# A change to a kernel

A Trainium2 kernel in Tile. Each change is traced through the code before it is run; then its result is given, and at the end why.

## The inputs

From the reference program:

~~~python
D_MODEL = 1024
BATCH = 1
SEQ = 1024
DEPTH = 1
MLSTM_HEADS = 4
MLSTM_HEAD_DIM = D_MODEL // MLSTM_HEADS
MLSTM_WIDTH = MLSTM_HEADS * MLSTM_HEAD_DIM
MLSTM_CONV = 4
MLSTM_CHUNK = 128
ATTN_GROUPS = ((128, 1), (512, 4), (2048, 16))
ATTN_HEADS_PER_GROUP = 8
ATTN_HEAD_DIM = 64
ATTN_N_GROUPS = len(ATTN_GROUPS)
ATTN_HEADS = ATTN_N_GROUPS * ATTN_HEADS_PER_GROUP
ATTN_WIDTH = ATTN_HEADS * ATTN_HEAD_DIM
ATTN_OUT = ATTN_HEADS_PER_GROUP * ATTN_HEAD_DIM
ATTN_BLOCK = 128
N_BUCKETS = 32
MAX_DISTANCE = 2048
D_FF = -(-8 * D_MODEL // (3 * 256)) * 256
EPS = 1e-6
IN_SIZES = (MLSTM_WIDTH, MLSTM_WIDTH, MLSTM_WIDTH, 2 * MLSTM_HEADS, MLSTM_WIDTH,
            ATTN_WIDTH, ATTN_WIDTH, ATTN_WIDTH, 2 * D_MODEL)
IN_WIDTH = sum(IN_SIZES)
kernel_name = "hybrid_mlstm_dilated_swa_gated"
_drawn_inputs = setup_inputs
def setup_inputs(seed: int = 0) -> dict:
    key = jax.random.key(seed)
    ks = jax.random.split(key, 20)
    nrm = lambda k, shape, scale: jax.random.normal(k, shape, jnp.float32) * scale
    x = jax.random.normal(ks[0], (BATCH, SEQ, D_MODEL), jnp.float32)
    norm_mix_g = 1.0 + nrm(ks[1], (DEPTH, D_MODEL), 0.02)
    w_in = nrm(ks[2], (DEPTH, D_MODEL, IN_WIDTH), D_MODEL ** -0.5)
    ig_bias = nrm(ks[3], (DEPTH, MLSTM_HEADS), 0.1)
    fg_bias = jnp.linspace(3.0, 6.0, MLSTM_HEADS, dtype=jnp.float32)[None] + nrm(ks[4], (DEPTH, MLSTM_HEADS), 0.1)
    b_gate_if = jnp.concatenate([ig_bias, fg_bias], axis=-1)
    conv_w = nrm(ks[5], (DEPTH, MLSTM_CONV, 2 * MLSTM_WIDTH), MLSTM_CONV ** -0.5)
    conv_b = nrm(ks[6], (DEPTH, 2 * MLSTM_WIDTH), 0.02)
    mlstm_norm_g = 1.0 + nrm(ks[7], (DEPTH, MLSTM_WIDTH), 0.02)
    w_proj_a = nrm(ks[8], (DEPTH, MLSTM_WIDTH, D_MODEL), MLSTM_WIDTH ** -0.5)
    w_proj_b = nrm(ks[9], (DEPTH, ATTN_OUT, D_MODEL), ATTN_OUT ** -0.5)
    w_out = nrm(ks[10], (DEPTH, D_MODEL, D_MODEL), D_MODEL ** -0.5)
    norm_ffn_g = 1.0 + nrm(ks[11], (DEPTH, D_MODEL), 0.02)
    w_gate = nrm(ks[12], (DEPTH, D_MODEL, D_FF), D_MODEL ** -0.5)
    w_up = nrm(ks[13], (DEPTH, D_MODEL, D_FF), D_MODEL ** -0.5)
    w_down = nrm(ks[14], (DEPTH, D_FF, D_MODEL), D_FF ** -0.5)
    rel_bias = nrm(ks[15], (N_BUCKETS, ATTN_HEADS), 0.5)
    norm_final_g = 1.0 + nrm(ks[16], (D_MODEL,), 0.02)
    return {"x": x, "norm_mix_g": norm_mix_g, "w_in": w_in, "b_gate_if": b_gate_if,
            "conv_w": conv_w, "conv_b": conv_b, "mlstm_norm_g": mlstm_norm_g,
            "w_proj_a": w_proj_a, "w_proj_b": w_proj_b, "w_out": w_out,
            "norm_ffn_g": norm_ffn_g, "w_gate": w_gate, "w_up": w_up, "w_down": w_down,
            "rel_bias": rel_bias, "norm_final_g": norm_final_g}
def setup_inputs(seed=0):
    import zlib
    import numpy as np
    out = dict(_drawn_inputs(seed))
    spreads = {}
    factors = {'norm_mix_g': 4.859,
     'conv_b': 64.0,
     'mlstm_norm_g': 22.676,
     'norm_ffn_g': 10.653,
     'norm_final_g': 23.332}
    for name, (base, spread) in spreads.items():
        noise = np.random.default_rng([zlib.crc32(name.encode()), seed]).standard_normal(out[name].shape)
        drawn = base * np.exp(spread * noise) if base else spread * noise
        out[name] = __import__('jax').numpy.asarray(drawn.astype(out[name].dtype))
    for name, factor in factors.items():
        out[name] = (out[name] * factor).astype(out[name].dtype)
    return out
~~~

## The kernel

This version passes the check below. Parts that the changes do not touch are left out, as marked.

~~~python
import math
from contextlib import ExitStack
import numpy as np
import concourse.bass as bass
import concourse.tile as tile
from concourse import mybir
from concourse._compat import with_exitstack
F32 = mybir.dt.float32
F32R = mybir.dt.float32r
I32 = mybir.dt.int32
AF = mybir.ActivationFunctionType
ALU = mybir.AluOpType
AX = mybir.AxisListType
PSUM = bass.MemoryType.PSUM
DRAM = bass.MemoryType.DRAM
P = 128
S = 1024
D = 1024
NT = S // P
KD = D // P
D_FF = 2816
EPS = 1e-6
NEG = -1e30
C_QM, C_KM, C_VM, C_IF, C_O = 0, 1024, 2048, 3072, 3080
C_QA, C_KA, C_VA, C_GA, C_GB = 4104, 5640, 7176, 8712, 9736
NH = 4
DH = 256
DIL = (1, 4, 8)
def f(ap):
    return ap.bitcast(F32)
@with_exitstack
def layer_kernel(ctx, tc, x, norm_mix_g, w_in, b_gate_if, conv_w, conv_b, mlstm_norm_g,
                 w_proj_a, w_proj_b, w_out, norm_ffn_g, w_gate, w_up, w_down, rel_bias,
                 norm_final_g, cst, oh, out):
    nc = tc.nc
    ACT, DVE, POOL, PE, SP = nc.scalar, nc.vector, nc.gpsimd, nc.tensor, nc.sync
    cp = ctx.enter_context(tc.tile_pool(name="cp", bufs=1))
    sb = ctx.enter_context(tc.tile_pool(name="sb", bufs=1))
    ps = ctx.enter_context(tc.tile_pool(name="ps", bufs=1, space=PSUM))
    dr = ctx.enter_context(tc.tile_pool(name="dr", bufs=1, space=DRAM))
    SBT = dict(raw=2, whi=3, wlo=3, h=16, t=12, sm=2, u=4, e=2, c=6, s=3, pt=2, bias=1, num=1, st=2)
    PST = dict(mm=3, S=2, PT=2, PV=1)
    cnt = [0]
    def T(tag, shape, dt=F32):
        cnt[0] += 1
        return sb.tile(list(shape), dt, tag=tag, bufs=SBT[tag], name=f"{tag}{cnt[0]}")
    def PS(tag, shape=(P, 512)):
        cnt[0] += 1
        return ps.tile(list(shape), F32, tag=tag, bufs=PST[tag], name=f"p{tag}{cnt[0]}")
    def C(name, shape, dt=F32):
        return cp.tile(list(shape), dt, tag=name, name=name)
    def small(n):
        cnt[0] += 1
        return cp.tile([P, n], F32, tag="small", bufs=24, name=f"small{cnt[0]}")
    cs = C("cs", (P, 2, P))
    ident, dneg = cs[:, 0, :], cs[:, 1, :]
    ACT.dma_start(cs, cst[:, 0:2 * P].rearrange("p (a b) -> p a b", b=P))
    x_t = [T("t", (P, D)) for t in range(NT)]
    def load_x(t):
        SP.dma_start(x_t[t], x[t * P:(t + 1) * P, :])
    def param_cols(name, srcs):
        n = sum(k for k, _ in srcs)
        rows, cols = T("s", (n, P)), C(name, (P, n))
        r0 = 0
        for k, src in srcs:
            SP.dma_start(rows[r0:r0 + k, :], src)
            r0 += k
        pp = PS("PV")
        PE.transpose(pp[:, :n], rows, ident[:n, :n])
        DVE.tensor_copy(cols, pp[:, :n])
        return cols
    load_x(0)
    g_mix = param_cols("g_mix", [(8, norm_mix_g.rearrange("(k p) -> k p", p=P))])
    load_x(1)
    def raw_piece(src, r0, nk, c0, ncol, tag="raw"):
        raw = T(tag, (P, nk, ncol))
        with tc.high_priority():
            SP.dma_start(raw, src[r0:r0 + nk * P, c0:c0 + ncol].rearrange("(k p) c -> p k c", p=P))
        return raw
    def split(dh, dl, src):
        with tc.high_priority():
            ACT.activation(dh, src, AF.Copy)
            POOL.tensor_tensor(dl, src, f(dh), op=ALU.subtract)
# ... lines 84 to 86 left out
    def rsqrt(dst, src, tag):
        n = dst.shape[-1]
        seed = C(f"rq_s{tag}", (P, n), I32)
        DVE.tensor_scalar(seed, src.bitcast(I32), -0.5, float(0x5F3759DF), op0=ALU.mult, op1=ALU.add)
        y = seed.bitcast(F32)
        t1 = C(f"rq_t{tag}", (P, n))
        for i in range(3):
            DVE.tensor_tensor(t1, y, y, op=ALU.mult)
            DVE.scalar_tensor_tensor(t1, t1, -0.5, src, op0=ALU.mult, op1=ALU.mult)
            DVE.scalar_tensor_tensor(dst, t1, 1.5, y, op0=ALU.add, op1=ALU.mult)
            y = dst
# ... lines 98 to 100 left out
    def inv_rms(dst, ssq, tag):
        n = dst.shape[-1]
        v, t1 = small(n), small(n)
        ACT.activation(t1, ssq, AF.Sqrt, bias=eps_c, scale=1.0 / D)
        DVE.tensor_scalar(v, ssq, 1.0 / D, EPS, op0=ALU.mult, op1=ALU.add)
        DVE.reciprocal(dst, t1)
        DVE.tensor_tensor(t1, dst, dst, op=ALU.mult)
        DVE.scalar_tensor_tensor(t1, t1, -0.5, v, op0=ALU.mult, op1=ALU.mult)
        DVE.scalar_tensor_tensor(dst, t1, 1.5, dst, op0=ALU.add, op1=ALU.mult)
    def sum_sq(ssq, xt):
        ACT.activation(T("sm", (P, D)), xt, AF.Square, accum_out=ssq)
    def norm_hT(src, dst, gcol, hT, groups, tag):
        t0 = 0
        for gi, n in enumerate(groups):
# ... lines 115 to 118 left out
            for j in range(n):
                DVE.tensor_scalar(dst[t0 + j], src[t0 + j], r[:, j:j + 1], None, op0=ALU.mult)
            per = 4 // n
            for k0 in range(0, KD, per):
                pt = PS(("S", "PV", "PT", "S", "PT")[(k0 // per) % 5], (P, per, n * P))
                for k in range(per):
                    for j in range(n):
                        PE.transpose(pt[:, k, j * P:(j + 1) * P], dst[t0 + j][:, (k0 + k) * P:(k0 + k + 1) * P], ident)
                for k in range(per):
                    kk = k0 + k
                    hi, lo = (h_[:, t0 * P:(t0 + n) * P] for h_ in hT[kk])
                    ACT.activation(hi, pt[:, k, :], AF.Copy, scale=gcol[:, kk:kk + 1])
                    DVE.scalar_tensor_tensor(lo, pt[:, k, :], gcol[:, kk:kk + 1], f(hi), op0=ALU.mult, op1=ALU.subtract)
            t0 += n
    hT = [(T("h", (P, S), F32R), T("h", (P, S), F32R)) for _ in range(KD)]
    norm_hT(x_t, x_t, g_mix, hT, (2, 2, 4), "m")
    x_t = None
    def w_tiles(src, r0, K, c0):
        res = [(T("whi", (P, K, P), F32R), T("wlo", (P, K, P), F32R)) for _ in range(2)]
        for p in range(0, K, 4):
            raw = raw_piece(src, r0 + p * P, 4, c0, 256)
            for m in range(2):
                split(res[m][0][:, p:p + 4, :], res[m][1][:, p:p + 4, :], raw[:, :, m * P:(m + 1) * P])
        return res
    def gemm_w(src, r0, K, c0, mov, evac):
        wt = w_tiles(src, r0, K, c0)
        for m, n in ((m, n) for m in range(2) for n in range(2)):
            wh, wl = wt[m]
            p = PS("mm")
            sl = slice(n * 512, (n + 1) * 512)
            for k in range(K):
                mh, ml = mov[k]
                PE.matmul(p, wh[:, k, :], mh[:, sl], start=(k == 0), stop=False)
                PE.matmul(p, wh[:, k, :], ml[:, sl], start=False, stop=False)
                PE.matmul(p, wl[:, k, :], mh[:, sl], start=False, stop=(k == K - 1))
            evac(m, n, p)
    def gemm_h(src, r0, c0, ncol, K, stat, evac, raws=None, ts=range(NT), tags=(("whi", "wlo"),) * 2, quick=False):
        pieces = []
        for kp in range(0, K, 4):
# ... lines 158 to 176 left out
        def __init__(self, lo_eng):
            self.lo_eng, self.t = lo_eng, {}
        def alloc(self, tag, *names):
            for nme in names:
                for k2 in range(2):
                    self.t[nme, k2] = (T(tag, (P, 2, 512), F32R), T(tag, (P, 2, 512), F32R))
        def put(self, name, k, src):
            hi, lo = (t_[:, k % 2, :] for t_ in self.t[name, k // 2])
            ACT.activation(hi, src, AF.Copy)
            self.lo_eng(name).tensor_tensor(lo, src, f(hi), op=ALU.subtract)
        def get(self, name):
            return [tuple(t_[:, k % 2, :] for t_ in self.t[name, k // 2]) for k in range(4)]
    PRODS = (("P1", "A11", "B11"), ("P7", "S3", "T3"), ("P6", "S2", "T2"), ("P5", "S1", "T1"),
             ("P2", "A12", "B21"), ("P4", "A22", "T4"), ("P3", "S4", "B22"))
    def w7(src, c0, done):
        r0, r1 = raw_piece(src, 0, 4, c0, 256), raw_piece(src, 4 * P, 4, c0, 256)
        a11, a21, a12, a22 = r0[:, :, :P], r0[:, :, P:], r1[:, :, :P], r1[:, :, P:]
        sa, sb_ = T("sm", (P, 2, 4, P)), T("sm", (P, 2, 4, P))
        s1, s2, s3, s4 = sa[:, 0], sa[:, 1], sb_[:, 0], sb_[:, 1]
        DVE.tensor_tensor(s1, a21, a22, op=ALU.add)
        DVE.tensor_tensor(s2, s1, a11, op=ALU.subtract)
        DVE.tensor_tensor(s3, a11, a21, op=ALU.subtract)
        DVE.tensor_tensor(s4, a12, s2, op=ALU.subtract)
        return w_forms(dict(A11=a11, S2=s2, S3=s3, S1=s1, A12=a12, A22=a22, S4=s4),
                       [pr[1] for pr in PRODS if pr[1] not in done])
    def w_forms(full, names):
        ops = {}
        for i in range(0, len(names), 2):
            two = names[i:i + 2]
            wh, wl = (T(tg, (P, len(two), 4, P), F32R) for tg in ("whi", "wlo"))
            for j, nme in enumerate(two):
                split(wh[:, j], wl[:, j], full[nme])
                ops[nme] = (wh[:, j], wl[:, j])
        return ops
    def run_s(ops, name, B, bank, start):
        fa, fb = next(pr[1:] for pr in PRODS if pr[0] == name)
        wh, wl = ops[fa]
        for k in range(4):
            bh, bl = B[fb][k]
            PE.matmul(bank, wh[:, k, :], bh, start=start and k == 0, stop=False, skip_group_check=True)
            PE.matmul(bank, wh[:, k, :], bl, start=False, stop=False, skip_group_check=True)
            PE.matmul(bank, wl[:, k, :], bh, start=False, stop=k == 3, skip_group_check=True)
    def gemm_s_front(src, c0, B, evac, utag):
        raw = T("raw", (P, KD, P))
        SP.dma_start(raw, src[:, c0:c0 + P].rearrange("(k p) c -> p k c", p=P))
        ops = w_forms(dict(A11=raw[:, 0:4, :], A12=raw[:, 4:8, :]), ["A11", "A12"])
        ba, u1 = PS("mm"), T(utag, (P, 512))
        run_s(ops, "P1", B, ba, True)
        ACT.activation(u1, ba, AF.Copy)
        run_s(ops, "P2", B, ba, False)
        evac(0, 0, ba, None)
        return u1
    def gemm_s(src, c0, B, evac, bk=("mm",) * 4, u1=None):
        front = u1 is not None
        ops = w7(src, c0, ("A11", "A12") if front else ())
        ba, bc, u2, u3 = PS(bk[0]), PS(bk[1]), T("u", (P, 512)), T("u", (P, 512))
        if not front:
            run_s(ops, "P1", B, ba, True)
            u1 = T("u", (P, 512))
            with tc.high_priority():
                ACT.activation(u1, ba, AF.Copy)
        run_s(ops, "P7", B, bc, True)
        run_s(ops, "P6", B, ba, front)
        with tc.high_priority():
            if front:
                DVE.tensor_tensor(u2, u1, ba, op=ALU.add)
            else:
                ACT.activation(u2, ba, AF.Copy)
            DVE.tensor_tensor(u3, u2, bc, op=ALU.add)
        bd = PS(bk[2])
        run_s(ops, "P5", B, bd, True)
        evac(1, 1, bd, u3)
        if not front:
            bx = PS(bk[3])
            run_s(ops, "P2", B, bx, True)
            evac(0, 0, bx, u1)
        run_s(ops, "P4", B, bc, False)
        evac(1, 0, bc, u2)
        run_s(ops, "P3", B, bd, False)
        evac(0, 1, bd, u2)
    def natural(t):
        return slice(t * P, (t + 1) * P)
    RC = P // 8 + 7
    R_d = dr.tile([3, 8, RC, 384], F32, name="R_d", tag="R_d")
    def bias_rows():
        rb = C("rb", (33, 24))
        DVE.memset(rb, 1.0)
        SP.dma_start(rb[0:32, :], rel_bias)
        for g in range(3):
            oh_s = T("s", (33, 384))
            SP.dma_start(oh_s, oh[:, g * 384:(g + 1) * 384])
            pr = PS("PV")
            PE.matmul(pr[:8, :384], rb[:, g * 8:(g + 1) * 8], oh_s, start=True, stop=True)
            rs_ = T("s", (8, 384))
            ACT.activation(rs_, pr[:8, :384], AF.Copy)
            SP.dma_start(R_d[g], rs_[:, None, :].to_broadcast([8, RC, 384]))
    def perm_views(g, ap_nat, n):
        d = DIL[g]
        return ap_nat if d == 1 else ap_nat.rearrange("p (n r) -> p r n", r=d)
    def perm_dst(g, tile_, n):
        d = DIL[g]
        if d == 1:
            return tile_[:, n * 512:(n + 1) * 512]
        w = 512 // d
        return tile_.rearrange("p (r n) -> p r n", r=d)[:, :, n * w:(n + 1) * w]
    def nat_view(g, tile_, half):
        d = DIL[g]
        if d == 1:
            return tile_[:, half * 512:(half + 1) * 512]
        return tile_.rearrange("p (n r) -> p r n", r=d)[:, half * d // 2:(half + 1) * d // 2, :]
    def perm_cols(g, ap512):
        d = DIL[g]
        return ap512 if d == 1 else ap512.rearrange("p (r n) -> p r n", r=d // 2)
    def key_tokens(g):
        d = DIL[g]
        if d == 1:
            return natural
        per = S // d // P
        def tok(t):
            r, nb = divmod(t, per)
            return slice(r + d * nb * P, r + d * nb * P + d * (P - 1) + 1, d)
        return tok
    def key_blocks(g, qt):
        if g == 0:
            return [qt - 1, qt] if qt else [qt]
        if g == 1:
            return [qt - 1, qt] if qt % 2 else [qt]
        return [qt]
    nums_d = [[dr.tile([P, S], F32, name=f"num_d{g}{i}", tag=f"num_d{g}{i}") for i in range(4)] for g in range(3)]
    ml_d = dr.tile([2, 3, 8, S], F32, name="ml_d", tag="ml_d")
    c_d = dr.tile([3, 8, S], F32, name="c_d", tag="c_d")
    def h_stat(toks):
        return lambda k, t: (hT[k][0][:, toks(t)], hT[k][1][:, toks(t)])
    va_d = {(Pi, g): dr.tile([S, 256], F32, name=f"va_d{Pi}{g}", tag=f"va_d{Pi}{g}") for Pi in range(2) for g in range(3)}
    vm_d = [dr.tile([P, NT, DH], F32, name=f"vm_d{h}", tag=f"vm_d{h}") for h in range(NH)]
    ifp, bif = C("ifp", (P, NT, 8)), C("bif", (P, 8))
    def mlstm_v(h):
        vd = vm_d[h]
        nco = 264 if h == NH - 1 else 256
        st = [None]
        def ev_v(t, p):
            if t % 2 == 0:
                st[0] = T("u", (P, 2, DH))
            DVE.tensor_copy(st[0][:, t % 2, :], p[:, 0:DH])
            if h == NH - 1:
                DVE.tensor_tensor(ifp[:, t, :], p[:, DH:DH + 8], bif, op=ALU.add)
            if t % 2:
                SP.dma_start(vd[:, t - 1:t + 1, :], st[0])
        gemm_h(w_in, 0, C_VM + h * DH, nco, KD, h_stat(natural), ev_v, raw0 if h == NH - 1 else None,
               tags=(("whi", "wlo"), ("whi", "wlo") if h == NH - 1 else ("num", "sm")))
    def w7v(src, c0):
        def pieces(r0, cc, tag):
            if tag == "raw":
                raw = raw_piece(src, r0, 4, cc, 256)
                return [raw[:, 0:2, :], raw[:, 2:4, :]]
            return [raw_piece(src, r0 + 2 * P * i, 2, cc, 256, tag) for i in range(2)]
# ... lines 333 to 336 left out
        def form(src_):
            wh, wl = T("whi", (P, 4, 256), F32R), T("wlo", (P, 4, 256), F32R)
            for i in range(2):
                split(wh[:, 2 * i:2 * i + 2, :], wl[:, 2 * i:2 * i + 2, :], src_[i])
            return wh, wl
# ... lines 342 to 352 left out
    def gemm_sv(ops, stat, evac):
        prods = dict((n_, (a_, b_)) for n_, a_, b_ in PRODS)
        def banks(tag):
            return [PS(tg, (P, 2, 256)) for tg in ("mm", tag)]
        def run(name, bk, start):
            wh, wl = ops[prods[name][0]]
            for j in range(4):
                o = bk[j // 2][:, j % 2, :]
                for k in range(4):
                    sh, sl = stat(prods[name][1], k, j)
                    PE.matmul(o, sh, wh[:, k, :], start=start and j % 2 == 0 and k == 0, stop=False, skip_group_check=True)
                    PE.matmul(o, sh, wl[:, k, :], start=False, stop=False, skip_group_check=True)
                    PE.matmul(o, sl, wh[:, k, :], start=False, stop=k == 3, skip_group_check=True)
        def us():
            return [T(tg, (P, 2, 256)) for tg in ("s", "pt")]
        ba = banks("S")
        run("P1", ba, True)
        u1 = [T("e", (P, 2, 256)) for _ in range(2)]
        for i in range(2):
            ACT.activation(u1[i], ba[i], AF.Copy)
        bc = banks("S")
        run("P7", bc, True)
        run("P6", ba, False)
        u2 = us()
        u3 = [T("s", (P, 2, 256)), T("bias", (P, 2, 256))]
        for i in range(2):
            ACT.activation(u2[i], ba[i], AF.Copy)
            DVE.tensor_tensor(u3[i], u2[i], bc[i], op=ALU.add)
        bd = banks("PT")
        run("P5", bd, True)
        for i in range(2):
            evac(1, 1, i, bd[i], u3[i])
        bx = banks("PT")
        run("P2", bx, True)
        for i in range(2):
            evac(0, 0, i, bx[i], u1[i])
# ... lines 389 to 394 left out
    def v_stat(name, k, j):
        return tuple(t_[:, j * P:(j + 1) * P] for t_ in Bq[name][k])
    def attn_v(g):
        def ev(m, n, jp, p, add):
            t_ = T("u", (P, 2, 256))
            DVE.tensor_tensor(t_, p, add, op=ALU.add)
            r0 = (4 * n + 2 * jp) * P
            SP.dma_start(va_d[m, g][r0:r0 + 2 * P, :].rearrange("(j p) c -> p j c", p=P), t_)
        gemm_sv(w7v(w_in, C_VA + g * 512), v_stat, ev)
    def mlstm_v2(h):
        def ev(m, n, jp, p, add):
            t_ = T("u", (P, 2, DH))
            DVE.tensor_tensor(t_, p, add, op=ALU.add)
            SP.dma_start(vm_d[h + m][:, 4 * n + 2 * jp:4 * n + 2 * jp + 2, :], t_)
        gemm_sv(w7v(w_in, C_VM + h * DH), v_stat, ev)
    def attn_unit(c0, g, name):
        qd = dr.tile([2, P, S], F32, name=name, tag=name)
        def ev(m, n, p, add):
            t_ = T("e", (P, 512))
            d = DIL[g]
            with tc.high_priority():
                if d == 1:
                    DVE.tensor_tensor(t_, p, add, op=ALU.add)
                    SP.dma_start(qd[m, :, n * 512:(n + 1) * 512], t_)
                else:
                    tv = t_.rearrange("p (r n) -> p r n", r=d)
                    DVE.tensor_tensor(tv, perm_views(g, p, n), perm_views(g, add, n), op=ALU.add)
                    SP.dma_start(perm_dst(g, qd[m], n), tv)
        gemm_s(w_in, c0, Bq, ev)
        return qd
    def mlstm_unit(c0, name):
        qd = dr.tile([2, P, S], F32, name=name, tag=name)
        def ev(m, n, p, add):
            t_ = T("e", (P, 512))
            with tc.high_priority():
                DVE.tensor_tensor(t_, p, add, op=ALU.add)
                SP.dma_start(qd[m, :, n * 512:(n + 1) * 512], t_)
        gemm_s(w_in, c0, Bq, ev)
        return qd
    def attn_core(Pi, g, hp, qd, kd, nm, ll):
        h0 = 4 * Pi + 2 * hp
        bt = T("bias", (P, 2, 256))
        for a in range(2):
            SP.dma_start(bt[:, a, :], bass.AP(tensor=R_d.tensor, offset=R_d.offset + (g * 8 + h0 + a) * RC * 384 + 127,
                                              ap=[[384 - 8, P // 8], [384 - 1, 8], [1, 256]]))
        nq = 4 if g == 2 else 2
        pv = None
        num = T("num", (P, S))
        for q0 in range(0, NT, nq):
            if q0 % 4 == 0:
                kt0 = key_blocks(g, q0)[0]
                nk = q0 + 4 - kt0
                qT, kT, vt = T("c", (P, 512)), T("c", (P, nk * P)), T("c", (P, nk, P))
                SP.dma_start(qT, qd[hp, :, q0 * P:q0 * P + 512])
                SP.dma_start(kT, kd[hp, :, kt0 * P:(kt0 + nk) * P])
                d, vd = DIL[g], va_d[Pi, g][:, hp * P:(hp + 1) * P]
                if g == 0:
                    SP.dma_start(vt, vd[kt0 * P:(kt0 + nk) * P, :].rearrange("(b p) c -> p b c", p=P))
                elif g == 1:
                    for r in range(2):
                        SP.dma_start(vt[:, 2 * r:2 * r + 2, :], vd.rearrange("(b p d) c -> d p b c", d=d, p=P)[kt0 // 2 + r])
                else:
                    SP.dma_start(vt, vd.rearrange("(p d) c -> p d c", d=d)[:, kt0:kt0 + nk, :])
            blocks = [[(qt, b) for b in key_blocks(g, qt)] for qt in range(q0, q0 + nq)]
            width = sum(len(b) for b in blocks) * P
            sps = [PS("S") for _ in range(2)]
            o = 0
            for bl in blocks:
                qt, b0 = bl[0]
                w = len(bl) * P
                for a in range(2):
                    PE.matmul(sps[a][:, o:o + w], qT[a * 64:(a + 1) * 64, qt % 4 * P:(qt % 4 + 1) * P],
                              kT[a * 64:(a + 1) * 64, (b0 - kt0) * P:(b0 - kt0) * P + w], start=True, stop=True)
                o += w
            if q0 % 4 == 0:
                pv = PS("PV")
            pTs = []
            for a in range(2):
                c = h0 + a
                sp = sps[a]
                s = T("s", (P, 512))
                lens = [len(b) for b in blocks]
                if len(set(lens)) == 1:
                    w = lens[0] * P
                    sv = s[:, :width].rearrange("p (q w) -> p q w", w=w)
                    DVE.scalar_tensor_tensor(sv, sp[:, :width].rearrange("p (q w) -> p q w", w=w), 0.125,
                                             bt[:, a, None, 256 - w:].to_broadcast([P, nq, w]), op0=ALU.mult, op1=ALU.add)
                    DVE.tensor_reduce(nm[:, q0:q0 + nq, c:c + 1], sv, axis=AX.X, op=ALU.max, negate=True)
                else:
                    o = 0
                    for bl in blocks:
                        w = len(bl) * P
                        DVE.scalar_tensor_tensor(s[:, o:o + w], sp[:, o:o + w], 0.125, bt[:, a, 256 - w:], op0=ALU.mult, op1=ALU.add)
                        DVE.tensor_reduce(nm[:, bl[0][0], c:c + 1], s[:, o:o + w], axis=AX.X, op=ALU.max, negate=True)
                        o += w
                o = 0
                for bl in blocks:
                    qt, w = bl[0][0], len(bl) * P
                    ACT.activation(s[:, o:o + w], s[:, o:o + w], AF.Exp, bias=nm[:, qt, c:c + 1],
                                   accum_out=ll[:, qt, c:c + 1])
                    o += w
                tp = PS("PT")
                for i in range(width // P):
                    PE.transpose(tp[:, i * P:(i + 1) * P], s[:, i * P:(i + 1) * P], ident)
                pT = T("pt", (P, 512))
                DVE.tensor_copy(pT[:, :width], tp[:, :width])
                pTs.append(pT)
            i = 0
            for bl in blocks:
                o = (bl[0][0] % 4) * P
                for j, (qt, b) in enumerate(bl):
                    for a in range(2):
                        PE.matmul(pv[a * 64:(a + 1) * 64, o:o + P], vt[:, b - kt0, a * 64:(a + 1) * 64],
                                  pTs[a][:, i * P:(i + 1) * P], start=(j == 0), stop=(j == len(bl) - 1))
                    i += 1
            if (q0 + nq) % 4 == 0:
                half = (q0 + nq) // 4 - 1
                DVE.tensor_copy(nat_view(g, num, half), perm_cols(g, pv))
        SP.dma_start(nums_d[g][2 * Pi + hp], num)
    def attn_rows(g, nm, ll):
        d = DIL[g]
        w = 512 // d
        for i, src in enumerate((nm, ll)):
            rows = [T("s", (8, 512)) for _ in range(2)]
            for half in range(2):
                pr = PS("S")
                for j in range(4):
                    PE.transpose(pr[:8, j * P:(j + 1) * P], src[:, half * 4 + j, :], ident)
                if d == 1:
                    DVE.tensor_copy(rows[half], pr[:8, :])
                else:
                    pv_ = pr.rearrange("p (r n) -> p r n", r=d // 2)
                    for n in range(2):
                        dv = rows[n].rearrange("p (n r) -> p r n", r=d)
                        DVE.tensor_copy(dv[:, half * d // 2:(half + 1) * d // 2, :], pv_[:8, :, n * w:(n + 1) * w])
            for n in range(2):
                SP.dma_start(ml_d[i, g, :, n * 512:(n + 1) * 512], rows[n])
    def attn_combine():
        R1, R2 = C("cmb0", (P, 3, 64)), C("cmb1", (P, 3, 64))
        mn, den = T("pt", (P, 64)), T("pt", (P, 64))
        for i, R in enumerate((R1, R2)):
            SP.dma_start(R, bass.AP(tensor=ml_d.tensor, offset=ml_d.offset + i * 24 * S, ap=[[64, P], [8 * S, 3], [1, 64]]))
        DVE.tensor_tensor(mn, R1[:, 0, :], R1[:, 1, :], op=ALU.min)
        DVE.tensor_tensor(mn, mn, R1[:, 2, :], op=ALU.min)
        DVE.tensor_tensor(R1, mn[:, None, :].to_broadcast([P, 3, 64]), R1, op=ALU.subtract)
        ACT.activation(R1, R1, AF.Exp)
        DVE.tensor_tensor(R2, R1, R2, op=ALU.mult)
        DVE.tensor_tensor(den, R2[:, 0, :], R2[:, 1, :], op=ALU.add)
        DVE.tensor_tensor(den, den, R2[:, 2, :], op=ALU.add)
        DVE.reciprocal(den, den)
        DVE.tensor_tensor(R1, R1, den[:, None, :].to_broadcast([P, 3, 64]), op=ALU.mult)
        SP.dma_start(bass.AP(tensor=c_d.tensor, offset=c_d.offset, ap=[[64, P], [8 * S, 3], [1, 64]]), R1)
    yb_d = [dr.tile([P, S], F32, name=f"yb_d{i}", tag=f"yb_d{i}") for i in range(4)]
    def attn_sum(i):
        for n in range(2):
            sl = slice(n * 512, (n + 1) * 512)
            acc = None
            for g in range(3):
                cb, nu = T("c", (P, 512)), T("c", (P, 512))
                base = c_d[g, 2 * i]
                for a in range(2):
                    SP.dma_start(cb[a * 64:(a + 1) * 64, :],
                                 bass.AP(tensor=base.tensor, offset=base.offset + a * S + n * 512, ap=[[0, 64], [1, 512]]))
                SP.dma_start(nu, nums_d[g][i][:, sl])
                DVE.tensor_tensor(nu, cb, nu, op=ALU.mult)
                if g:
# ... lines 561 to 564 left out
    gt_d = dr.tile([24, P, S], F32, name="gt_d", tag="gt_d")
    G_A, G_B, G_O = 0, 8, 16
    gate_units = [(G_B + 2 * u, C_GB + u * 256) for u in range(4)] + [(G_O + 2 * u, C_O + u * 256) for u in range(4)] + \
        [(G_A + 2 * u, C_GA + u * 256) for u in range(4)]
    def gate_evac(i0):
        def ev(m, n, p, add):
            t_ = T("e", (P, 512))
            with tc.high_priority():
                DVE.tensor_tensor(t_, p, add, op=ALU.add)
                ACT.activation(t_, t_, AF.Tanh, scale=0.5)
                SP.dma_start(gt_d[i0 + m, :, n * 512:(n + 1) * 512], t_)
        return ev
    def load_gate(tag, i, n):
        t_ = T(tag, (P, 512))
        SP.dma_start(t_, gt_d[i, :, n * 512:(n + 1) * 512])
        return t_
# ... lines 581 to 584 left out
    g_ml, g_ffn, cb_ = C("g_ml", (P, KD)), pm_[:, 8:16], pm_[:, 16:32]
    DVE.tensor_scalar(g_ml, pm_[:, 0:8], 0.5, None, op0=ALU.mult)
    cw = pm_[:, 32:96].rearrange("p (j k) -> p k j", j=4)
    SP.dma_start(bif, bass.AP(tensor=b_gate_if.tensor, offset=b_gate_if.offset, ap=[[0, P], [1, 8]]))
    nm_d = dr.tile([NH, S], F32, name="nm_d", tag="nm_d")
    gates = {}
    def mlstm_gates():
        n = NT * NH
        ig, fg = ifp[:, :, 0:4], ifp[:, :, 4:8]
        def G(name):
            return C("g_" + name, (P, NT, NH))
        ezwq = T("s", (P, 4, NT, NH))
        e, z, w, q = (ezwq[:, i] for i in range(4))
        DVE.scalar_tensor_tensor(e, fg, -1.0, fg, op0=ALU.mult, op1=ALU.max)
        ACT.activation(e, e, AF.Exp, scale=-1.0)
        DVE.tensor_scalar(z, e, 2.0, None, op0=ALU.add)
        DVE.reciprocal(z, z)
        DVE.tensor_tensor(z, z, e, op=ALU.mult)
        DVE.tensor_tensor(w, z, z, op=ALU.mult)
        DVE.tensor_scalar(q, w, 1.0 / 19, None, op0=ALU.mult)
        for j in range(17, 1, -2):
            DVE.scalar_tensor_tensor(q, q, 1.0 / j, w, op0=ALU.add, op1=ALU.mult)
        DVE.scalar_tensor_tensor(q, q, 1.0, z, op0=ALU.add, op1=ALU.mult)
        DVE.tensor_scalar(q, q, -2.0, None, op0=ALU.mult)
        lf = G("lf")
        DVE.scalar_tensor_tensor(lf, fg, 0.0, q, op0=ALU.min, op1=ALU.add)
        c2 = T("s", (P, 2, P))
        SP.dma_start(c2, cst[:, 2 * P:].rearrange("p (a b) -> p a b", b=P))
        tri, ones = c2[:, 0, :], c2[:, 1, :]
        pb = PS("PV")
        lff = lf.rearrange("p i h -> p (i h)")
        PE.matmul(pb[:, 0:n], tri, lff, start=True, stop=True)
        PE.matmul(pb[:, n:2 * n], ones, lff, start=True, stop=True)
        b, tot, c = G("b"), G("tot"), G("c")
        DVE.tensor_copy(b.rearrange("p i h -> p (i h)"), pb[:, 0:n])
        DVE.tensor_copy(tot.rearrange("p i h -> p (i h)"), pb[:, n:2 * n])
        DVE.tensor_tensor(c, ig, b, op=ALU.subtract)
# ... lines 622 to 625 left out
        DVE.tensor_tensor_scan(cm, cT, cT, NEG, op0=ALU.max, op1=ALU.max)
# ... lines 627 to 640 left out
        SP.dma_start(bass.AP(tensor=nm_d.tensor, offset=nm_d.offset, ap=[[P, NT], [S, NH], [1, P]]), nT)
# ... lines 642 to 645 left out
        ACT.activation(em, em, AF.Exp, scale=-1.0)
        c1 = C("g_c1", (P, NT, NH))
        wi, wk, dec = C("g_wi", (P, NT, NH)), C("g_wk", (P, NT, NH)), C("g_dec", (P, NT // 2, NH))
        DVE.tensor_tensor(c1, c, tot, op=ALU.add)
# ... lines 650 to 660 left out
    ya_d = [dr.tile([P, S], F32, name=f"ya_d{k}", tag=f"ya_d{k}") for k in range(KD)]
    def conv_silu(qd, base, a):
        xr, y = T("c", (P, 2, 259)), T("c", (P, 2, 256))
        rd = qd.rearrange("m p s -> p m s")
# ... lines 665 to 676 left out
        DVE.scalar_tensor_tensor(y, th, 1.0, y, op0=ALU.add, op1=ALU.mult)
        return y
    def mlstm_core(h, qd, kd):
        em, c0, c1, wi, wk, dec = (gates[n_] for n_ in ("em", "c", "c1", "wi", "wk", "dec"))
        st8 = None
        for hf in range(2):
# ... lines 683 to 688 left out
            for aa in range(2):
# ... lines 690 to 695 left out
                def nbc(i):
                    return nb[:, (i % 4) * P:(i % 4 + 1) * P]
# ... lines 698 to 717 left out
                E = T("pt", (P, 384))
# ... lines 719 to 798 left out
        DVE.tensor_tensor(lo, t1s[k], f(hi), op=ALU.subtract)
    ORDER = "m0 a00 a01 r0 m1 a10 a11 r1 m2 a20 a21 r2 c m3 g0 s0 g1 s1 g2 s2 g3 s3 g8 g9 g10 g11".split()
# ... lines 801 to 805 left out
    def gate_unit(i):
        i0, c0 = gate_units[i]
        gemm_s(w_in, c0, Bq, gate_evac(i0))
    nm, ll = ([C(f"{n_}{g}", (P, NT, 8)) for g in range(3)] for n_ in ("nm", "ll"))
    def attn_pair(g, Pi):
        qd = attn_unit(C_QA + g * 512 + Pi * 256, g, f"qa_d{g}{Pi}")
        kd = attn_unit(C_KA + g * 512 + Pi * 256, g, f"ka_d{g}{Pi}")
        for hp in range(2):
            attn_core(Pi, g, hp, qd, kd, nm[g], ll[g])
    def mlstm_head(h):
        qd = mlstm_unit(C_QM + h * DH, f"qm_d{h}")
        kd = mlstm_unit(C_KM + h * DH, f"km_d{h}")
        gate_unit(4 + h)
        mlstm_core(h, qd, kd)
# ... lines 820 to 832 left out
    mB_d = dr.tile([KD, P, S], F32, name="mB_d", tag="mB_d")
    def load_split(src, tag):
        res = [(T(tag, (P, S), F32R), T(tag, (P, S), F32R)) for _ in src]
        for s_, (hi, lo) in zip(src, res):
            for n in range(2):
                t_, sl = T("c", (P, 512)), slice(n * 512, (n + 1) * 512)
                SP.dma_start(t_, s_[:, sl])
                split(hi[:, sl], lo[:, sl], t_)
        return res
    def merge_b():
        ybs = load_split(yb_d, "t")
        qa = forms_a()
        for u in range(4):
            def ev_z(m, n, p):
                t_ = load_gate("s" if m == 0 else "pt", G_B + 2 * u + m, n)
                DVE.scalar_tensor_tensor(t_, t_, 1.0, p, op0=ALU.add, op1=ALU.mult)
                SP.dma_start(mB_d[2 * u + m, :, n * 512:(n + 1) * 512], t_)
            gemm_w(w_proj_b, 0, 4, u * 256, ybs, ev_z)
        return qa
# ... lines 852 to 855 left out
        def put(kt, n, t_):
            if n == 0 or kt < 6:
                pr = T("h" if n == 0 else "t" if kt < 4 else "sm", (P, 2, 512), F32R)
                hi, lo = pr[:, 0], pr[:, 1]
            else:
                hi, lo = T("c", (P, 512), F32R), T("c", (P, 512), F32R)
            mg[kt][n] = (hi, lo)
            ACT.activation(hi, t_, AF.Copy)
            (DVE if kt > 5 or n == 0 else POOL).tensor_tensor(lo, t_, f(hi), op=ALU.subtract)
        def fetch(n):
            for kt in range(6):
                t_ = T(("st", "bias", "st", "num")[kt % 4], (P, 512))
                SP.dma_start(t_, mg_d[kt, :, n * 512:(n + 1) * 512])
                put(kt, n, t_)
# ... lines 870 to 893 left out
        def load(tg, k, n):
            t_ = T(tg, (P, 512))
            SP.dma_start(t_, ya_d[k][:, n * 512:(n + 1) * 512])
            return t_
# ... lines 898 to 908 left out
        def late():
            qa.alloc("t", "T4", "B22")
            t2 = qa.get("T2")
            for k in range(4):
                y21, y22, x2 = load("c", 4 + k, 0), load("c", 4 + k, 1), T("c", (P, 512))
                DVE.tensor_tensor(x2, f(t2[k][0]), f(t2[k][1]), op=ALU.add)
                DVE.tensor_tensor(y21, y21, x2, op=ALU.subtract)
                qa.put("T4", k, y21)
                qa.put("B22", k, y22)
        return qa, late
    mg_d = dr.tile([6, P, S], F32, name="mg_d", tag="mg_d")
    wo = []
    AB = ("mm", "mm", "S", "PT")
    qa, late = merge_b()
    mg = merge_a(qa, late)
    x1_d = dr.tile([S, D], F32, name="x1_d", tag="x1_d")
    act_d = dr.tile([512, S], F32, name="act_d", tag="act_d")
    f_d = [dr.tile([P, 512], F32, name=f"f_d{k}", tag=f"f_d{k}") for k in range(KD)]
# ... lines 927 to 932 left out
    def mg_stat(k, t):
        return tuple(t_[:, t % 4 * P:(t % 4 + 1) * P] for t_ in mg[k][t // 4])
# ... lines 935 to 937 left out
            def ev(t, p):
                sl = slice(u * 256, (u + 1) * 256)
                DVE.scalar_tensor_tensor(acc[t][:, sl], p, 0.5, acc[t][:, sl], op0=ALU.mult, op1=ALU.add)
# ... lines 941 to 985 left out
    NB = D_FF // 256
    NS = 9
    FORMS = ("B11", "T2", "B21", "T3", "T1", "T4", "B22")
    fm_d = [{nme: dr.tile([P, 512], F32, name=f"fm_d{b}{nme}", tag=f"fm_d{b}{nme}") for nme in FORMS} for b in range(NS)]
# ... lines 990 to 993 left out
        def ev_g(m, n, p, add):
            t_ = sil[m, n] = T("c", (P, 512))
            if add is not None:
                DVE.tensor_tensor(t_, p, add, op=ALU.add)
                p = t_
            ACT.activation(t_, p, AF.Silu)
        def ev_u(m, n, p, add):
            t_ = sil[m, n]
            if add is None:
                DVE.tensor_tensor(t_, t_, p, op=ALU.mult)
            else:
                xu = T("s", (P, 512))
                DVE.tensor_tensor(xu, p, add, op=ALU.add)
                DVE.tensor_tensor(t_, t_, xu, op=ALU.mult)
            if b >= NS:
                SP.dma_start(act_d[(2 * (b - NS) + m) * P:(2 * (b - NS) + m + 1) * P, n * 512:(n + 1) * 512], t_)
# ... lines 1010 to 1026 left out
    X = [[T("c", (P, 2, 256)) for _ in range(2)] for _ in range(2)]
    BK, nf = 3, [-1]
    DTAG = dict(B11="t", T2="h", B21="t", T3="t", T1="h", T4="h", B22="h")
    for B in range(NS // BK):
# ... lines 1031 to 1045 left out
        for cg in range(2):
            def wpiece(half, m, tags):
                c0 = cg * 512 + m * 256
                rows = w_down[B * BK * 256:(B + 1) * BK * 256, c0:c0 + 256].rearrange("(k i p) c -> i p k c", i=2, p=P)[half]
                res, k0 = [], 0
                for tg, nk in tags:
                    t_ = T(tg, (P, nk, 256))
                    SP.dma_start(t_, rows[:, k0:k0 + nk, :])
                    res.append((t_, slice(k0, k0 + nk)))
                    k0 += nk
                return res
# ... lines 1057 to 1060 left out
            def form(src_):
                wh, wl = T("whi", (P, BK, 256), F32R), T("wlo", (P, BK, 256), F32R)
                for t_, ks in src_:
                    split(wh[:, ks, :], wl[:, ks, :], t_)
                return wh, wl
# ... lines 1066 to 1069 left out
            DVE.tensor_tensor(a21_, a11_, a21_, op=ALU.subtract)
            allk = slice(0, BK)
            for nme, src_ in (("S2", [(s2, allk)]), ("A12", a12), ("S3", a21), ("S1", [(s1, allk)]), ("A22", a22)):
                ops[nme] = form(src_)
# ... lines 1074 to 1078 left out
            def banks():
                nb[0] += 1
                return [PS(tg, (P, 2, 256)) for tg in ("mm", ("S", "PT")[nb[0] % 2])]
            def run(nme, af, bk, start):
                wh, wl = ops[af]
                for j in range(4):
                    o = bk[j // 2][:, j % 2, :]
                    for k in range(BK):
                        sh, sl = (fo[nme][k][:, i, j * P:(j + 1) * P] for i in range(2))
                        PE.matmul(o, sh, wh[:, k, :], start=start and j % 2 == 0 and k == 0, stop=False, skip_group_check=True)
                        PE.matmul(o, sh, wl[:, k, :], start=False, stop=False, skip_group_check=True)
                        PE.matmul(o, sl, wh[:, k, :], start=False, stop=k == BK - 1, skip_group_check=True)
            def to_acc(m, n, bk):
                sl = slice(cg * 512 + m * 256, cg * 512 + (m + 1) * 256)
                for j in range(4):
                    a_ = acc[4 * n + j][:, sl]
                    DVE.tensor_tensor(a_, a_, bk[j // 2][:, j % 2, :], op=ALU.add)
            def to_x(bk, first=False):
                for i in range(2):
                    if first:
                        ACT.activation(X[cg][i], bk[i], AF.Copy)
                    else:
                        DVE.tensor_tensor(X[cg][i], X[cg][i], bk[i], op=ALU.add)
            ba = banks()
            run("B11", "A11", ba, True)
            to_x(ba, B == 0)
            bb = banks()
            run("T2", "S2", bb, True)
            to_x(bb)
            run("B21", "A12", ba, False)
            to_acc(0, 0, ba)
            bc = banks()
            run("T3", "S3", bc, True)
            to_acc(1, 1, bc)
            bd = banks()
            run("T1", "S1", bd, True)
            to_acc(1, 1, bd)
            run("T4", "A22", bc, False)
# ... lines 1117 to 1122 left out
    gf = T("h", (P, D))
    SP.dma_start(gf, bass.AP(tensor=norm_final_g.tensor, offset=norm_final_g.offset, ap=[[0, P], [1, D]]))
    K4 = 2 * (NB - NS)
    ac, wd = [], []
    for c in range(2):
        wd.append([])
        for k0 in range(0, K4, 2):
            raw = T("raw", (P, 2, 512))
# ... lines 1131 to 1135 left out
    for k in range(K4):
        pair = T("t", (P, S), F32R), T("t", (P, S), F32R)
        for n in range(2):
            sl = slice(n * 512, (n + 1) * 512)
            nf[0] += 1
            ar = T(("pt", "pt", "bias", "e", "e", "st", "st")[nf[0] % 7], (P, 512))
            SP.dma_start(ar, act_d[k * P:(k + 1) * P, sl])
            split(pair[0][:, sl], pair[1][:, sl], ar)
        ac.append(pair)
    for t in range(NT):
        ssq, sd = small(2), small(1)
        for c in range(2):
            p = PS("mm")
            for k in range(K4):
                (ah, al), (wh, wl) = (t_[:, natural(t)] for t_ in ac[k]), wd[c][k]
                PE.matmul(p, ah, wh, start=(k == 0), stop=False)
                PE.matmul(p, ah, wl, start=False, stop=False)
                PE.matmul(p, al, wh, start=False, stop=(k == K4 - 1))
            sl = slice(c * 512, (c + 1) * 512)
            DVE.tensor_tensor(acc[t][:, sl], acc[t][:, sl], p, op=ALU.add)
            ACT.activation(T("s", (P, 512)), acc[t][:, sl], AF.Square, accum_out=ssq[:, c:c + 1])
        DVE.tensor_tensor(ssq[:, 0:1], ssq[:, 0:1], ssq[:, 1:2], op=ALU.add)
        inv_rms(sd, ssq[:, 0:1], f"o{t}")
        for c in range(2):
            sl = slice(c * 512, (c + 1) * 512)
            DVE.scalar_tensor_tensor(acc[t][:, sl], acc[t][:, sl], sd, gf[:, sl], op0=ALU.mult, op1=ALU.mult)
            (SP if c else ACT).dma_start(out[t * P:(t + 1) * P, sl], acc[t][:, sl])
_INS = ["x", "norm_mix_g", "w_in", "b_gate_if", "conv_w", "conv_b", "mlstm_norm_g", "w_proj_a",
        "w_proj_b", "w_out", "norm_ffn_g", "w_gate", "w_up", "w_down", "rel_bias", "norm_final_g"]
def _constants():
    idx = np.arange(P)
    ident = np.eye(P, dtype=np.float32)
    tri = (idx[:, None] <= idx[None, :]).astype(np.float32)
    dneg = np.where(idx[:, None] > idx[None, :], NEG, 0.0).astype(np.float32)
    ones = np.ones((P, P), np.float32)
    cst = np.concatenate([ident, dneg, tri, ones], axis=1)
    oh = np.zeros((33, 3, 384), np.float32)
    for g, dil in enumerate(DIL):
        for j in range(384):
            d = 255 - j
            if d < 0 or d > P or (g == 2 and d % 2):
                oh[32, g, j] = NEG
                continue
            n = d * dil
            b = n if n < 16 else min(31, 16 + int(np.float32(math.log(n / 16) / math.log(2048 / 16) * 16)))
            oh[b, g, j] = 1.0
    return cst, oh.reshape(33, 3 * 384)
def kernel(**inputs):
    import concourse.bacc as _bacc
    import concourse.tile as _tile
    from concourse.bass_utils import run_bass_kernel_spmd as _run
    nc = _bacc.Bacc("TRN2", target_bir_lowering=False, num_devices=1)
    arrays, args = {}, []
    for name in _INS:
        a = np.asarray(inputs[name])
        if name not in ("rel_bias", "norm_final_g"):
            a = a[0]
        arrays[f"in_{name}"] = np.ascontiguousarray(a)
    arrays["in_cst"], arrays["in_oh"] = _constants()
    for name, a in arrays.items():
        args.append(nc.dram_tensor(name, a.shape, mybir.dt.from_np(a.dtype), kind="ExternalInput").ap())
    out = nc.dram_tensor("out", (1, S, D), F32, kind="ExternalOutput").ap()
    with _tile.TileContext(nc, schedule_with_timeline_sim=True) as tc:
        layer_kernel(tc, *args, out[0])
    r = _run(nc, [arrays], core_ids=[0])
    return r.results[0]["out"]
~~~

## The check

Each version is built for the chip and then run in the instruction-level simulator with its race detector on. The run must end, and the outputs must be finite and agree with the reference within bounds. A version can fail by a data race, a semaphore race, a deadlock, NaN or inf, wrong values, a read of memory that it has not written, or a refusal by the build. The simulator fills memory that was never written with NaN and refuses most reads of bytes that still belong to an earlier tile. Tile gives a tile its slot at its first write; tiles of one tag take their slots in the order in which the code first writes them, while other ready work may be reordered; a deadlock over slots is found when the kernel is built.

## Change 1, to the kernel above

~~~diff
--- before.py
+++ after.py
@@ -25,7 +25,7 @@
 C_QA, C_KA, C_VA, C_GA, C_GB = 4104, 5640, 7176, 8712, 9736
 NH = 4
 DH = 256
-DIL = (1, 4, 8)
+DIL = (1, 4, 16)
 def f(ap):
     return ap.bitcast(F32)
 @with_exitstack
@@ -432,12 +432,14 @@
         gemm_s(w_in, c0, Bq, ev)
         return qd
     def attn_core(Pi, g, hp, qd, kd, nm, ll):
+        if g == 2:
+            return attn_core64(Pi, hp, qd, kd, nm, ll)
         h0 = 4 * Pi + 2 * hp
         bt = T("bias", (P, 2, 256))
         for a in range(2):
             SP.dma_start(bt[:, a, :], bass.AP(tensor=R_d.tensor, offset=R_d.offset + (g * 8 + h0 + a) * RC * 384 + 127,
                                               ap=[[384 - 8, P // 8], [384 - 1, 8], [1, 256]]))
-        nq = 4 if g == 2 else 2
+        nq = 2
         pv = None
         num = T("num", (P, S))
         for q0 in range(0, NT, nq):
@@ -450,11 +452,9 @@
                 d, vd = DIL[g], va_d[Pi, g][:, hp * P:(hp + 1) * P]
                 if g == 0:
                     SP.dma_start(vt, vd[kt0 * P:(kt0 + nk) * P, :].rearrange("(b p) c -> p b c", p=P))
-                elif g == 1:
+                else:
                     for r in range(2):
                         SP.dma_start(vt[:, 2 * r:2 * r + 2, :], vd.rearrange("(b p d) c -> d p b c", d=d, p=P)[kt0 // 2 + r])
-                else:
-                    SP.dma_start(vt, vd.rearrange("(p d) c -> p d c", d=d)[:, kt0:kt0 + nk, :])
             blocks = [[(qt, b) for b in key_blocks(g, qt)] for qt in range(q0, q0 + nq)]
             width = sum(len(b) for b in blocks) * P
             sps = [PS("S") for _ in range(2)]
@@ -510,6 +510,55 @@
             if (q0 + nq) % 4 == 0:
                 half = (q0 + nq) // 4 - 1
                 DVE.tensor_copy(nat_view(g, num, half), perm_cols(g, pv))
+        SP.dma_start(nums_d[g][2 * Pi + hp], num)
+    def attn_core64(Pi, hp, qd, kd, nm, ll):
+        g, h0 = 2, 4 * Pi + 2 * hp
+        d, vd = DIL[g], va_d[Pi, g][:, hp * P:(hp + 1) * P]
+        bt = T("bias", (P, 2, 256))
+        for a in range(2):
+            for e in range(2):
+                SP.dma_start(bt[e * 64:(e + 1) * 64, a, 0:64],
+                             bass.AP(tensor=R_d.tensor, offset=R_d.offset + (g * 8 + h0 + a) * RC * 384 + 255,
+                                     ap=[[384 - 8, 8], [384 - 1, 8], [1, 64]]))
+        num = T("num", (P, S))
+        for H in range(2):
+            qT, kT, vt = T("c", (P, 512)), T("c", (P, 512)), T("c", (P, 4, P))
+            for t_, src in ((qT, qd), (kT, kd)):
+                SP.dma_start(t_, src[hp, :, H * 512:(H + 1) * 512])
+            for u in range(2):
+                SP.dma_start(vt[u * 64:(u + 1) * 64], vd.rearrange("(n r) c -> n r c", r=d)[:, 8 * H + 4 * u:8 * H + 4 * u + 4, :])
+            sps = [PS("S") for _ in range(2)]
+            for q, u, e in ((q, u, e) for q in range(2) for u in range(2) for e in range(2)):
+                r = slice((4 * u + 2 * q + e) * 64, (4 * u + 2 * q + e + 1) * 64)
+                for a in range(2):
+                    PE.matmul(sps[a][e * 64:(e + 1) * 64, (2 * q + u) * 64:(2 * q + u + 1) * 64],
+                              qT[a * 64:(a + 1) * 64, r], kT[a * 64:(a + 1) * 64, r], start=True, stop=True)
+            pv, pTs = PS("PV"), []
+            for a in range(2):
+                c = h0 + a
+                s = T("s", (P, 512))
+                sv = s[:, :256].rearrange("p (b w) -> p b w", w=64)
+                DVE.scalar_tensor_tensor(sv, sps[a][:, :256].rearrange("p (b w) -> p b w", w=64), 0.125,
+                                         bt[:, a, None, 0:64].to_broadcast([P, 4, 64]), op0=ALU.mult, op1=ALU.add)
+                DVE.tensor_reduce(nm[:, 4 * H:4 * H + 4, c].rearrange("p (u q) -> p q u", u=2),
+                                  sv.rearrange("p (q u) w -> p q u w", q=2), axis=AX.X, op=ALU.max, negate=True)
+                for q in range(2):
+                    for u in range(2):
+                        t, o = 4 * H + 2 * u + q, (2 * q + u) * 64
+                        ACT.activation(s[:, o:o + 64], s[:, o:o + 64], AF.Exp, bias=nm[:, t, c:c + 1],
+                                       accum_out=ll[:, t, c:c + 1])
+                tp = PS("PT")
+                for q in range(2):
+                    PE.transpose(tp[:, q * P:(q + 1) * P], s[:, q * P:(q + 1) * P], ident)
+                pT = T("pt", (P, 512))
+                DVE.tensor_copy(pT[:, :256], tp[:, :256])
+                pTs.append(pT)
+            for q, u, e in ((q, u, e) for q in range(2) for u in range(2) for e in range(2)):
+                r = 4 * u + 2 * q + e
+                for a in range(2):
+                    PE.matmul(pv[a * 64:(a + 1) * 64, r * 64:(r + 1) * 64], vt[u * 64:(u + 1) * 64, 2 * q + e, a * 64:(a + 1) * 64],
+                              pTs[a][u * 64:(u + 1) * 64, q * P + e * 64:q * P + (e + 1) * 64], start=True, stop=True)
+            DVE.tensor_copy(nat_view(g, num, H), perm_cols(g, pv))
         SP.dma_start(nums_d[g][2 * Pi + hp], num)
     def attn_rows(g, nm, ll):
         d = DIL[g]
@@ -1173,7 +1222,7 @@
     for g, dil in enumerate(DIL):
         for j in range(384):
             d = 255 - j
-            if d < 0 or d > P or (g == 2 and d % 2):
+            if d < 0 or d > P:
                 oh[32, g, j] = NEG
                 continue
             n = d * dil
~~~

### Trace

1. Hunks in order.
- `DIL[2]` goes from 8 to 16. It feeds `perm_views`, `perm_dst`, `nat_view`, `perm_cols`, `attn_rows` and `_constants`.
- `attn_core` sends g=2 to `attn_core64`. `nq` is always 2.
- The g=2 branch of the `vt` load is removed. The else branch now serves g=1 only.
- New `attn_core64`: tags bias, num, c (3 tiles per H), s, pt; PSUM tags S (2 slots), PV, PT; 64×64 matmuls at row offsets 0/64 and column offsets 0/64.
- `oh` loses the odd-distance mask for g=2, and the bucket uses n = d·16.

2. Layout of `qd` and `kd`. `attn_unit` with d=16 gives `tv` as (r=16, n=32). `perm_dst` gives (r=16, n=64)[n·32:(n+1)·32]. Column r·64+m therefore holds token 16m+r. Half H covers residues 8H..8H+7, and local residue r sits at columns r·64 of `qT` and `kT`. All 1024 columns are written by the four `evac` calls of `gemm_s`.

3. Bias. `R_d` holds RC = 23 identical rows of 384 per head. The pattern `[[376,8],[383,8],[1,64]]` at offset 255 puts partition p = 8i+j, column x at 255+376i+383j+x, which is row i+j, entry 255−p+x.
- The distance is 255−(255−p+x) = p−x. It is masked with NEG when negative and is at most 63.
- The entry ranges over 192..318, and the row is at most 14, below 23.
- The token distance is (p−x)·16, which matches `n = d * dil`. The window of 2048/16 = 128 steps exceeds 63.
- Only `bt[:, a, 0:64]` is read, and both e halves write it.

4. Score matmuls. The output is `sps[a][e*64.., (2q+u)*64..]` and the operands are `qT[a*64:(a+1)*64]` and `kT[a*64:(a+1)*64]`. Can two row tiles hit one bank? The row tile is a, and each a has its own PSUM tile. Within one bank only the column tile e varies. Every matmul is `start=True, stop=True` on its own columns, so clearing the bits loses no partial sum. Columns 0..255 are written on all 128 partitions, and only `[:, :256]` is read.

5. Statistics. Partition (e, m) of block (q, u) is residue 4u+2q+e. Its permuted position inside the half is (2u+q)·128 + e·64 + m, so the tile is t = 4H+2u+q.
- `rearrange("p (u q) -> p q u", u=2)` gives index 2u+q, and the Exp uses `t = 4*H+2*u+q` with `o = (2q+u)*64`. The two agree.
- In `attn_rows`, w = 32 and `pv_` is (r=8, n=64). `dv` is (r=16, n=32)[8·half:8·half+8]. The shapes match at (8,8,32).

6. Transposes. `s[:, q*128:(q+1)*128]` has columns (u, key), so `tp[:, q*P..]` has partitions (u, key) and columns (e, query). Columns 0..255 are written before the `[:, :256]` copy. The `s` columns 256..511 are never read.

7. Values. `vd` as (n=64, r=16, c) sliced at `8H+4u .. +4` gives `vt[u*64+key, j]` = residue 8H+4u+j. With j = 2q+e this is the right residue. For H=1, u=1 the slice is 12:16, within bounds. The output columns r·64 run over 0..511. `perm_cols` gives (8,64) and `nat_view` gives (16,64)[8H:8H+8], so the arithmetic holds.

8. PV matmuls and their bank. All 16 per H write the single tile `pv = PS("PV")`, which is one bank. The operands are `vt[u*64:(u+1)*64, ...]` and `pTs[a][u*64:(u+1)*64, ...]`, so the row tile is u. The output partitions are `a*64:(a+1)*64`, so the column tile is a. The loop for q=0 runs as follows:
- (u0,e0,a0): row 0, partitions 0–63, columns 0–63.
- (u0,e0,a1): row 0, partitions 64–127, columns 0–63.
- (u0,e1,a0): row 0, partitions 0–63, columns 64–127.
- (u0,e1,a1): row 0, partitions 64–127, columns 64–127.
- (u1,e0,a0): row 64, partitions 0–63, columns 256–319.
- (u1,e0,a1): row 64, partitions 64–127, columns 256–319.

For q=1 the loop returns to row 0 at columns 128–191. It ends on (u1,e1,a1) at columns 448–511.

9. Do these conflict? The Trainium skill, "PSUM — Partial Sum Buffer", states that different column tiles may share a bank on disjoint partitions. It also states that different row tiles may not access one bank at the same time and that software must synchronise them. Two such writes into one bank and quadrant were measured to raise the collision error.
- The Trainium skill, "TensorE: Matmul & The Clock Gate", states that matmuls start and end in program order, but those on distinct row groups run concurrently, a few nanoseconds apart. Program order therefore does not separate them.
- Here (u0,e1,a0) and (u1,e0,a0) both write quadrants 0–1 of the bank, two instructions apart.
- (u0,e1,a1) and (u1,e0,a1) both write quadrants 2–3 in the same way.
- Disjoint columns do not help, because the unit is bank × quadrant.

10. Does any wait fall between them? Tile gives these two TensorE writes to one tile queue order only. The u=0 and u=1 matmuls read the same tiles. `pTs[0]` and `pTs[1]` come from one copy each and have already been waited for by the first two matmuls. The only possible later wait is the second `vt` DMA (u=1), which precedes the first u=1 matmul and says nothing about completion of the u=0 matmuls. The switches u1→u0 and u0→u1 in q=1 need no wait at all. The removed g=2 path used `vt[:, b-kt0, ...]` over all 128 rows, a single row tile, so this overlap is new. The conflict stands.

11. Slots. Tag c needs 3 tiles per H out of 6. Tags S (2 of 2), pt (2 of 2), PT (1 or 2 of 2), s (up to 2 of 3) and PV (1 of 1) follow the same order of writes and reads, and each is released by reads that precede the next H's needs. No tile is larger than before: `vt` is 2 KiB and `bt` is 2 KiB per partition. No cycle forms.

12. Remaining places. `key_blocks(2, ·)` is no longer reached from `attn_core`. `key_tokens(2)` would compute `per = 0`, but no printed line calls it. Parts of `attn_sum`, `gemm_sv` and `w7v` are left out and are not judged. The reduce has a 4-D input with a strided fp32 output, and its shapes match at (P,2,2).

13. Weighing. Indices, bias, statistics and initialisation all check out, so wrong values or unwritten reads are unlikely. The one fault followed through is steps 8–10: TensorE writes from row tiles 0 and 64 into one PSUM bank and quadrant with no semaphore between them. It is present on every schedule from the first `attn_core64` call. The forecast is a PSUM bank conflict reported as a data race, with a build-time refusal of the same pattern as the second possibility.

Verdict before the run: it fails with a data race (chance of passing: 20 in 100).

### Result

The version failed with a data race.

~~~text
PsumBankConflict: PSUM bank conflict (core 0): PE WRITE(pPV1360_8176) and the earlier PE WRITE(pPV1360_8176) both use PSUM bank 0, partitions 0-31, and nothing orders them: the earlier instruction is PE instruction #4341 and engine PE is only synchronized with PE instructions through #4332. PSUM collision: two Tensor Engine matmuls from different row tiles (stationary operands at SBUF partitions 0 and 64, tiling mode 64x64) write the same PSUM bank quadrant (partitions 0-63 and 0-63) without ordering. The PE array runs different row tiles of one tiling mode concurrently; on trn2 this is NRT error 1004 (PSUM_COLLISION) at 4 or more fp32 columns per matmul and silently wrong sums at 1-2 columns.
Prior Instruction I-8203 :  PE Matmult out=[dt.float32@pPV1360_8176_set+64:[[512, 64], [1, 64]]] in=[dt.float32@pt1363_8187_set+64:[[512, 64], [1, 64]], dt.float32@c1357_8153_set+128:[[512, 64], [1, 64]]] start_tensor_calc=True stop_tensor_calc=True tile_size=(64, 64) tile_position=(0, 0) 
Current Instruction I-8205 :  PE Matmult wait:S[DMAHW3_49]>=752 out=[dt.float32@pPV1360_8176_set+256:[[512, 64], [1, 64]]] in=[dt.float32@pt1363_8187_set+32768:[[512, 64], [1, 64]], dt.float32@c1357_8153_set+32768:[[512, 64], [1, 64]]] start_tensor_calc=True stop_tensor_calc=True tile_size=(64, 64) tile_position=(64, 0) 
~~~

## Trying a fix

Steps 8–10 of the trace found this fault: pPV1360_8176 is `pv`, I-8203 is (u0,e1,a0) at column 64, and I-8205 is (u1,e0,a0) at column 256. Each row tile `u` needs its own bank; tag S can lend one once `sps` has been read.

~~~diff
--- before.py
+++ after.py
@@ -534,5 +534,5 @@
                     PE.matmul(sps[a][e * 64:(e + 1) * 64, (2 * q + u) * 64:(2 * q + u + 1) * 64],
                               qT[a * 64:(a + 1) * 64, r], kT[a * 64:(a + 1) * 64, r], start=True, stop=True)
-            pv, pTs = PS("PV"), []
+            pvs, pTs = [PS("PV"), PS("S")], []
             for a in range(2):
                 c = h0 + a
@@ -557,7 +557,9 @@
                 r = 4 * u + 2 * q + e
                 for a in range(2):
-                    PE.matmul(pv[a * 64:(a + 1) * 64, r * 64:(r + 1) * 64], vt[u * 64:(u + 1) * 64, 2 * q + e, a * 64:(a + 1) * 64],
+                    PE.matmul(pvs[u][a * 64:(a + 1) * 64, r * 64:(r + 1) * 64], vt[u * 64:(u + 1) * 64, 2 * q + e, a * 64:(a + 1) * 64],
                               pTs[a][u * 64:(u + 1) * 64, q * P + e * 64:q * P + (e + 1) * 64], start=True, stop=True)
-            DVE.tensor_copy(nat_view(g, num, H), perm_cols(g, pv))
+            for u in range(2):
+                rs = slice(4 * u, 4 * u + 4)
+                DVE.tensor_copy(nat_view(g, num, H)[:, rs, :], perm_cols(g, pvs[u])[:, rs, :])
         SP.dma_start(nums_d[g][2 * Pi + hp], num)
     def attn_rows(g, nm, ll):
~~~

`pvs[0]` receives only row tile 0 and `pvs[1]` only row tile 64; two live tiles never share a bank. The PSUM total stays 3+2+2+1 banks. Tag S is first written as `sps[0]`, `sps[1]`, `pvs[1]`, and each is released by a DVE read that needs no later S tile, so no cycle arises. The copies read columns 0–255 and 256–511, all written. The remaining risk is a value error the first fault hid, perhaps in left-out lines. Chance of passing: 86 in 100.

The patched version passed the check.

The passing run confirms the repair: `pvs[0]` takes only row tile 0 and `pvs[1]` only row tile 64. The patched version was not run on a chip. It cures the fault and keeps the whole change. `pvs[1]` holds one of the two S slots, so the next pass's second score tile may have to wait for its copy. The printed score matmuls already give each row tile `a` its own `sps[a]`.

## Why change 1 failed

The deciding rule is that of the Trainium skill, "PSUM — Partial Sum Buffer": different row tiles may not access one bank at the same time, and software must synchronise them. Between two TensorE writes to one tile, with no other engine's access to it between them, Tile adds nothing beyond queue order. Before change 1 the PV matmuls contracted over all 128 rows of `vt`, so there was a single row tile.

A chip would be harmed too (not run): the page reports error 1004 at 4 or more fp32 columns, and these matmuls write 64.

The trace in hindsight. The forecast was right. Steps 8–10 decided it and hold: step 9 named the reported pair, and step 10 foresaw a DMA wait, likely the second `vt` load, as the only one on the first u=1 matmul. The result settles step 13's open doubt: the build accepted the pattern and the simulator reported it. The patched version keeps the bias, score and statistics lines of steps 3–6, and its pass supports their arithmetic. Step 12 judged no left-out code.

To carry over. When a change splits a matmul's contraction into 32-row or 64-row operand slices that fall in different row tiles of one tiling mode, check that each row tile writes its own PSUM tile, or that a wait for the earlier matmul's completion or an explicit drain stands between their writes to one bank and quadrant. Disjoint columns in one bank and TensorE program order do not separate them.
